# A change to a kernel

A Trainium2 kernel in raw Bass. Each change is traced through the code before it is run; then its result is given, and at the end why.

## The inputs

From the reference program:

~~~python
D_MODEL = 1024
BATCH = 1
SEQ = 2048
DEPTH = 1
DN_HEADS = 4
DN_HEAD_DIM = 128
DN_WIDTH = DN_HEADS * DN_HEAD_DIM
DN_CONV = 5
DN_CHUNK = 64
N_DIR = 2
SWA_Q_HEADS = 8
SWA_KV_HEADS = 2
SWA_HEAD_DIM = 64
SWA_WIDTH = SWA_Q_HEADS * SWA_HEAD_DIM
SWA_KV_WIDTH = SWA_KV_HEADS * SWA_HEAD_DIM
WINDOW = 128
BLOCK = 128
ROPE_THETA = 10000.0
EPS = 1e-6
MIX_WIDTH = DN_WIDTH + SWA_WIDTH
SPLITS = (DN_WIDTH, DN_WIDTH, DN_WIDTH, DN_WIDTH, N_DIR * DN_HEADS, N_DIR * DN_HEADS,
          SWA_WIDTH, SWA_KV_WIDTH, SWA_KV_WIDTH, SWA_WIDTH)
IN_WIDTH = 4 * DN_WIDTH + 2 * N_DIR * DN_HEADS + 2 * SWA_WIDTH + 2 * SWA_KV_WIDTH
CHUNK = 64
N_LEFT_CHUNKS = 8
BAND = (N_LEFT_CHUNKS + 1) * CHUNK
ATT_HEADS = 8
ATT_HEAD_DIM = 64
D_ATT = ATT_HEADS * ATT_HEAD_DIM
D_CONV = D_MODEL // 2
CONV_WIDTH = 3
MAX_REL = 128
N_REL = 2 * MAX_REL + 1
NEG_BIG = -1e30
IN_SIZES = (D_ATT, D_ATT, D_ATT, D_ATT, D_CONV, D_CONV, D_CONV, D_CONV, D_MODEL, D_MODEL)
IN_COLS = sum(IN_SIZES)
def setup_inputs(seed=0):
    out = dict(first_inputs(seed))
    for name, value in second_inputs(seed + 1).items():
        if name != "x":
            out[name + "_2"] = value
    return out
def setup_inputs(seed=0):
    import zlib
    import numpy as np
    out = dict(_drawn_inputs(seed))
    spreads = {}
    factors = {'norm_w': 3.812,
     'dn_out_norm_w': 19.309,
     'swa_q_norm_w': 8.0,
     'swa_k_norm_w': 8.0,
     'swa_sinks': 8.0,
     'rel_bias_2': 64.0,
     'conv_b_2': 64.0,
     'norm_g_2': 8.0,
     'w_att_out_2': 5.694}
    for name, (base, spread) in spreads.items():
        noise = np.random.default_rng([zlib.crc32(name.encode()), seed]).standard_normal(out[name].shape)
        drawn = base * np.exp(spread * noise) if base else spread * noise
        out[name] = __import__('jax').numpy.asarray(drawn.astype(out[name].dtype))
    for name, factor in factors.items():
        out[name] = (out[name] * factor).astype(out[name].dtype)
    return out
~~~

## The kernel

This version passes the check below. Parts that the changes do not touch are left out, as marked.

~~~python
from contextlib import ExitStack
import numpy as np
import concourse.bass as bass
from concourse import mybir
F32 = mybir.dt.float32
F32R = mybir.dt.float32r
BF16 = mybir.dt.bfloat16
I32 = mybir.dt.int32
ALU = mybir.AluOpType
ACT = mybir.ActivationFunctionType
AX_X = mybir.AxisListType.X
P = 128
SEQ = 2048
TILES = SEQ // P
# ... lines 15 to 17 left out
NCOL = 512
# ... lines 19 to 30 left out
HD = 64
# ... lines 32 to 35 left out
HUGE = 3e38
START = 1
# ... lines 38 to 40 left out
        self.nc, self.name, self.stack, self.used, self.last = nc, name, ExitStack(), [], last
# ... lines 42 to 54 left out
    def sb(self, name, shape, dt=F32):
        return self.stack.enter_context(self.nc.sbuf_tensor(f"{self.name}_{name}", shape, dt))
    def ps(self, name, shape):
        return self.stack.enter_context(self.nc.psum_tensor(f"{self.name}_{name}", shape, F32))
    def sem(self, name):
        self.used.append(self.nc.alloc_semaphore(f"{self.name}_{name}"))
        engines = (self.nc.gpsimd, self.nc.scalar, self.nc.vector, self.nc.tensor, self.nc.gpsimd)
        engines[len(self.used) % len(engines)].sem_inc(self.used[-1], START)
        return self.used[-1]
    def sems(self, name, n):
        return [self.sem(f"{name}{i}") for i in range(n)]
# ... lines 66 to 70 left out
        mm = nc.tensor.matmul(out, al, bh, start=False, stop=(last and i == n - 1))
    return mm
def keep_warm(nc, out, warm, n):
    for _ in range(n):
        nc.tensor.matmul(out, warm[:, 0:P], warm[:], start=True, stop=True)
# ... lines 76 to 86 left out
    raw = [c.sb(f"wraw{s}", [P, KT, P]) for s in range(2)]
    whi = [c.sb(f"whi{s}", [P, KT, P], F32R) for s in range(2)]
    wlo = [c.sb(f"wlo{s}", [P, KT, P], F32R) for s in range(2)]
# ... lines 90 to 92 left out
        at = slice(g * NCOL, (g + 1) * NCOL)
        mm = split_products(nc, out[:, at], [(whi[:, k, :], wlo[:, k, :], hi[:, k, at], lo[:, k, at])
                                             for k in range(KT)])
# ... lines 96 to 99 left out
    PAIRS = TILES // 2
    with Ctx(nc, "np", USED) as c:
        S = range(2)
        raw, whi, wlo = weight_tiles(c)
        wrow = c.sb("wrow", [P, DM])
        ident = c.sb("ident", [P, P])
# ... lines 106 to 121 left out
        turned = c.sems("turned", 2)
# ... lines 123 to 300 left out
            def turn(p):
                for e, t, s, at in rows_of(p):
                    pe.wait_ge(xs_ready[s], t // 4 + 1 + START)
                    pe.wait_ge(h_lo[e], p + START)
                    for k in range(KT):
                        part = slice(k * P, (k + 1) * P)
                        mm = nc.tensor.transpose(pt[e][:, part], xb[s][:, part], ident[:])
                    mm.then_inc(turned[e], 1)
# ... lines 309 to 348 left out
        S = range(2)
        raw = [c.sb(f"wraw{s}", [P, 2, WR]) for s in S]
        whi = c.sb("whi", [P, KT, WR], F32R)
        wlo = c.sb("wlo", [P, KT, WR], F32R)
        ob = [c.sb(f"ob{s}", [P, WR]) for s in S]
        ident = c.sb("ident", [P, P])
# ... lines 355 to 382 left out
        normed = c.sems("normed", 2)
# ... lines 384 to 611 left out
        whi = c.sb("whi", [P, KT, WIDTH], F32R)
        wlo = c.sb("wlo", [P, KT, WIDTH], F32R)
        ob = [c.sb(f"ob{s}", [P, WIDTH]) for s in range(2)]
        logits = c.sb("logits", [P, TILES, 2 * GATES])
        tri = c.sb("tri", [P, 3, P])
        bias = c.sb("bias", [P, GATES])
# ... lines 618 to 665 left out
            def store(t):
                sp.wait_ge(copied[t % 2], t // 2 + 1 + START)
                sp.dma_start(out[t], ob[t % 2][:]).then_inc(stored[t % 2], 16)
# ... lines 669 to 786 left out
def delta_scan(nc, consts, z_masks, t1_masks, pack, gates, o, warm):
# ... lines 788 to 795 left out
    with Ctx(nc, "ds", USED) as c:
        ident = c.sb("ident", [P, P])
# ... lines 798 to 803 left out
        gb = [[c.sb(f"gb{d}{b}", [P, GB, 4]) for b in B] for d in D]
# ... lines 805 to 811 left out
        t1 = [c.sb(f"t1{d}", [P, 4, HP]) for d in D]
# ... lines 813 to 819 left out
        ob = [c.sb(f"ob{d}", [P, W]) for d in D]
        state = [c.sb(f"state{d}", [P, 4, P]) for d in D]
        ps = [c.ps(f"ps{d}", [P, 4, W]) for d in D]
# ... lines 823 to 827 left out
        gate_in = [c.sems(f"gate_in{d}", 2) for d in D]
# ... lines 829 to 890 left out
            def load_gates(i, b, d):
                sp.dma_start(gb[d][b][:], gates[d, tile_of(d, i), :, 4 * GA:].rearrange(
                    "p (k h) -> p k h", h=4)).then_inc(gate_in[d][b], 16)
# ... lines 894 to 1000 left out
            def turn(k, b, n, d):
                dve.wait_ge(u_copied[d], k * NL + n + START)
                if d == 0:
                    ins = nc.vector.transpose(tt[d][:], u[d][b][:])
                else:
                    for g in B:
                        ins = nc.vector.transpose(tt[d][side(g, d)], u[d][b][at_half[g]])
                ins.then_inc(tt_done[d], 1)
# ... lines 1009 to 1035 left out
                def turns(n):
                    if more:
                        for d in D:
                            turn(i + 1, 1 - b, n, d)
# ... lines 1040 to 1209 left out
        def _(pe):
# ... lines 1211 to 1231 left out
            def level_u(k, n):
# ... lines 1233 to 1236 left out
                for h in range(4):
                    for d in D:
                        for g in B:
                            rows = side(g, d)
# ... lines 1241 to 1263 left out
            def last_x(k):
# ... lines 1265 to 1267 left out
                for h in range(4):
                    for d in D:
                        near, turned = at_half[d], side(d, d)
# ... lines 1271 to 1370 left out
def gates_rope(nc, raw, first_split, hi, lo, gate_out, consts, rows, norm_row, cos, sin, out, warm):
    NH = 10
    W = NH * HD
# ... lines 1374 to 1376 left out
    PAIRS = TILES // 2
    with Ctx(nc, "gr", USED) as c:
        S = range(2)
        whi = [first_split[0], c.sb("whi1", [P, KT, P], F32R)[:]]
        wlo = [first_split[1], c.sb("wlo1", [P, KT, P], F32R)[:]]
        ob = [c.sb(f"ob{s}", [P, NCOL]) for s in S]
        ident = c.sb("ident", [P, P])
# ... lines 1384 to 1389 left out
        st = [c.sb(f"st{s}", [P, 4, 2, NH]) for s in S]
# ... lines 1391 to 1414 left out
        scaled = c.sems("scaled", 2)
        turned = c.sems("turned", 2)
# ... lines 1417 to 1423 left out
        def _(sp):
# ... lines 1425 to 1438 left out
            def store(u):
                s = u % 2
                sp.wait_ge(copied[s], u // 2 + 1 + START)
                sp.dma_start(gate_out[u // 4, :, (u % 4) * NCOL:(u % 4 + 1) * NCOL], ob[s][:]).then_inc(stored[s], 16)
# ... lines 1443 to 1566 left out
        def _(act):
# ... lines 1568 to 1587 left out
            def copy_turned(t):
                s = t % 2
                act.wait_ge(turned[s], t // 2 + 1 + START)
                act.wait_ge(rope_stored, 16 * t + START)
                nc.scalar.copy(yt[:].rearrange("p a t -> p (a t)"), pt[s][:, 0:5 * P]).then_inc(turn_copied[s], 1)
                act.wait_ge(turn_copied[s], t // 2 + 1 + START)
                act.dma_start(out[t], yt[:]).then_inc(rope_stored, 16)
# ... lines 1595 to 1617 left out
        def _(pe):
            def unit(u):
# ... lines 1620 to 1625 left out
                split_products(nc, pp[s][:], [(whi[n % 2][:, k, :], wlo[n % 2][:, k, :], hi[:, k, at], lo[:, k, at])
                                              for k in range(KT)]).then_inc(product[s], 1)
            def turn(t):
                s = t % 2
                pe.wait_ge(scaled[s], t // 2 + 1 + START)
                pe.wait_ge(turn_copied[s], t // 2 + START)
                for a in range(5):
                    mm = nc.tensor.transpose(pt[s][:, a * P:(a + 1) * P], y[s][:, a, :], ident[:])
                mm.then_inc(turned[s], 1)
            keep_warm(nc, pp[0][:], warm, 4)
            for p in range(PAIRS):
                unit(2 * p)
                if p == 0:
                    pe.wait_ge(const_in, N_CONST + START)
                if p > 0:
                    turn(2 * p - 1)
# ... lines 1642 to 1648 stand in the diff
    first, end, ahead = span
    scale = float(HD) ** -0.5
# ... lines 1651 to 1656 stand in the diff
        sink = c.sb("sink", [P, 2, 8])
# ... lines 1658 to 1666 stand in the diff
        rd = [c.sb(f"rd{half}", [P, 2, P]) for half in S]
# ... lines 1668 to 1685 stand in the diff
        inverted = c.sems("inverted", 2)
        den_inv = c.sems("den_inv", 2)
        spread_done = c.sems("spread_done", 2)
        rd_copied = c.sems("rd_copied", 2)
        normed = c.sems("normed", 2)
        half_done = c.sems("half_done", 2)
        half_gated = c.sem("half_gated")
        if merge:
            merge_in = c.sem("merge_in")
            merge_w_in = c.sem("merge_w_in")
            merge_hi = c.sem("merge_hi")
            merge_lo = c.sem("merge_lo")
        gate_in = c.sems("gate_in", 2)
        stored = c.sems("stored", 2)
        bias_in = c.sems("bias_in", PAIRS)
        if later:
# ... lines 1702 to 1707 left out
            head_eps = c.sems("head_eps", 2)
            head_root = c.sem("head_root")
# ... lines 1710 to 1712 left out
        sinks = sink_rows is not None
        n_const = 1 + 2 * sinks
        bias_parts = 1 if sinks else PAIRS
        LD = load_tile.n_dma
        def wait(eng, sem, count):
            if count > 0:
                eng.wait_ge(sem, count + START)
        def span_of(t):
# ... lines 1721 to 1732 stand in the diff
            sp.dma_start(ident[:], consts[:, C_ID * P:(C_ID + 1) * P]).then_inc(const_in, 16)
            for part in range(bias_parts):
                load_bias(sp, bias, part).then_inc(bias_in[part], 16)
            if sinks:
                for a in range(2):
                    sp.dma_start(sink[:, a, :], sink_rows.to_broadcast([P, 8])).then_inc(const_in, 16)
            if later:
                w_out, delta_o, gate_rows, norm_row, ident_src = later.sources
                for s in S:
                    for d in range(2):
                        sp.dma_start(later.of[s][:, d, :], delta_o[d, s]).then_inc(delta_in[s], 16)
            with sp.Fori(1, TILES) as t:
                sp.wait_ge(tile_in, t * (LD * 16) + START)
                load_tile(sp, t, qr, kr, vr, tile_in)
            if merge:
                sp.dma_start(merge.raw[:, 0:4, :], merge.w_att[0]).then_inc(merge_w_in, 16)
                sp.dma_start(merge.raw[:, 4:8, :], merge.w_conv[0]).then_inc(merge_w_in, 16)
                sp.dma_start(merge.clo[:].bitcast(F32), merge.yconv.rearrange("m p t -> p m t")).then_inc(merge_in, 16)
                sp.wait_ge(merge_w_in, 32 + START)
                sp.wait_ge(merge_in, 16 + START)
            if later:
                sp.dma_start(later.raw[:], w_out).then_inc(raw_in, 16)
                sp.dma_start(later.wrow[:], norm_row.to_broadcast([P, P])).then_inc(row_const_in, 16)
                sp.dma_start(later.ident[:], ident_src[:, C_ID * P:(C_ID + 1) * P]).then_inc(row_const_in, 16)
                for s in S:
                    sp.dma_start(later.gate[s][:], gate_rows[s]).then_inc(row_const_in, 16)
# ... lines 1759 to 1762 left out
        if later:
            @block.gpsimd
            def _(pool):
                for s in S:
                    pool.wait_ge(delta_in[s], 32 + START)
                    of = later.of[s]
                    nc.gpsimd.tensor_tensor(of[:, 0, :], of[:, 0, :], of[:, 1, :], ALU.add).then_inc(both_summed[s], 1)
                    pool.wait_ge(both_summed[s], 1 + START)
# ... lines 1771 to 1849 stand in the diff
                        den_sum[half], 1)
                    dve.wait_ge(den_sum[half], t + 1 + START)
                nc.vector.reciprocal(den[s][:, 3, at], den[s][:, 0, at]).then_inc(inverted[half], 1)
                dve.wait_ge(inverted[half], t + 1 + START)
                wait(dve, spread_done[half], t)
                nc.vector.tensor_copy(rden[half][:].rearrange("p r (g d) -> p (r g) d", g=2),
                                      den[s][:, 3, at].unsqueeze(2).to_broadcast([P, 4, HD])).then_inc(den_inv[half], 1)
# ... lines 1857 to 1865 stand in the diff
                    dve.wait_ge(gate_in[s], 16 * u + 16 + START)
                    dve.wait_ge(half_done[half], t + 1 + START)
                    ins = nc.vector.tensor_tensor(ob[s][:, pair, :], ob[s][:, pair, :], gb[s][:, pair, :], ALU.mult)
                    ins.then_inc(normed[s] if half else half_gated, 1)
                elif half:
                    dve.wait_ge(half_done[half], t + 1 + START)
                    dve.sem_inc(normed[s], 1)
# ... lines 1873 to 1919 stand in the diff
                                     AX_X).then_inc(head_summed[s], 1)
                dve.wait_ge(head_summed[s], 1 + START)
                nc.vector.tensor_scalar(later.st[s][:, 1, :], later.st[s][:, 0, :], 1.0 / P, EPS, ALU.mult,
                                        ALU.add).then_inc(head_eps[s], 1)
            def round_off(i):
# ... lines 1925 to 1959 stand in the diff
                act.wait_ge(sink_diff[half], t + 1 + START)
                nc.scalar.activation(den[s][:, 2, at], den[s][:, 1, at], ACT.Exp).then_inc(sink_exp[half], 1)
# ... lines 1962 to 2015 stand in the diff
            return stack.enter_context(nc.sbuf_tensor(f"ahead_{name}", shape, dt))
        self.sources = w_out, delta_o, gate_rows, norm_row, consts
        self.raw = sb("raw", [P, KT, DM])
        self.whi = sb("whi", [P, KT, DM], F32R)
        self.wlo = sb("wlo", [P, KT, DM], F32R)
        self.of = [sb(f"of{s}", [P, 2, DN_W]) for s in range(2)]
        self.gate = [sb(f"gate{s}", [P, DN_W]) for s in range(2)]
        self.st = [sb(f"st{s}", [P, 4, 4]) for s in range(2)]
        self.wrow = sb("wrow", [P, P])
        self.ident = sb("ident", [P, P])
    PIECES = 16
    def piece(self, tile, i):
        half = slice((i % 2) * NCOL, (i % 2 + 1) * NCOL)
        return tile[:, i // 2, half]
def mix_output(nc, delta_o, sw_fm, gate_rows, gate_fm, ahead, x, out, warm):
    W = DN_W
    with Ctx(nc, "mo", USED) as c:
        S = range(2)
        ident, wrow, whi, wlo = ahead.ident, ahead.wrow, ahead.whi, ahead.wlo
        of, gate, st = ahead.of, ahead.gate, ahead.st
# ... lines 2036 to 2094 left out
        def _(dve):
            def rows(j, t):
# ... lines 2097 to 2175 left out
        def _(pe):
            def turn(j, t):
                i, s, u = of_pair(j, t)
                pe.wait_ge(m["gated"][s], u + 1 + START)
                pe.wait_ge(m["lo_ready"][s], u + START)
                for k in range(4):
                    mm = nc.tensor.transpose(pt[s][:, k * P:(k + 1) * P], mix[s][:, k * P:(k + 1) * P], ident[:])
                mm.then_inc(m["turned"][s], 1)
# ... lines 2184 to 2217 left out
def norm_combine(nc, name, x, norm_row, consts, chi, clo, later, w_first, w_raw, w_split, warm):
    PAIRS = TILES // 2
    with Ctx(nc, name, USED) as c:
        S = range(2)
# ... lines 2222 to 2224 left out
        ident = c.sb("ident", [P, P])
# ... lines 2226 to 2236 left out
        turned = c.sems("turned", 4)
# ... lines 2238 to 2256 left out
        def tile(n, e):
            return (TILES // 2) * (1 - n % 2) + 4 * e + n // 2
# ... lines 2259 to 2288 left out
        def _(act):
            def roots(n):
                q = n % 2
                for e in S:
# ... lines 2293 to 2295 left out
                    nc.scalar.activation(xs[s][:], xb[s][:], ACT.Square,
                                         accum_out=stat[q][:, 0, e:e + 1]).then_inc(sumsq[q], 1)
# ... lines 2298 to 2393 left out
STEPS = 7
# ... lines 2395 to 2401 left out
def project_second(nc, w_tiles, conv_w, consts, chi, clo, later, raw, w_split, qk, v_rows, z, yconv, sig, warm):
    KINDS = second_units()
    NU = len(KINDS)
# ... lines 2405 to 2419 left out
        S = range(2)
        t1 = c.sb("t1", [P, K4W, P])
        t2 = c.sb("t2", [P, K4W, P])
        whi = [w_split[0]] + [c.sb(f"whi{i}", [P, K4W, P], F32R)[:] for i in range(1, STEPS)]
        wlo = [w_split[1]] + [c.sb(f"wlo{i}", [P, K4W, P], F32R)[:] for i in range(1, STEPS)]
# ... lines 2425 to 2428 left out
        ob = [c.sb(f"ob{s}", [P, 2, NCOL]) for s in S]
# ... lines 2430 to 2433 left out
        ident = c.sb("ident", [P, P])
# ... lines 2435 to 2503 left out
            def store(b, u):
                R, j, what = UNITS[u]
                if what in PLAIN:
                    out, first = PLAIN[what]
                    m = 2 * (j - first) + COLS_OF[b]
                    at = slice(R * HALF + ROWS_OF[b] * NCOL, R * HALF + (ROWS_OF[b] + 1) * NCOL)
                    if what == "qk":
                        sp.wait_ge(added[b], u + 1 + START)
                    else:
                        sp.wait_ge(shaped[b], shapes(b, u) + 1 + START)
                    sp.dma_start(out[m, :, at], out_block(b)).then_inc(stored[b], 16)
# ... lines 2515 to 2819 left out
        def sb(name, shape, dt):
            return stack.enter_context(nc.sbuf_tensor(f"merge_{name}", shape, dt))
        self.yconv, self.w_att, self.w_conv = yconv, w_att, w_conv
        self.clo = sb("clo", [P, 4, SEQ], F32R)
        self.raw = sb("raw", [P, 8, P], F32)
        self.whi = sb("whi", [P, 8, P], F32R)
        self.wlo = sb("wlo", [P, 8, P], F32R)
class FinalAhead:
    def __init__(self, nc, stack, w_out):
        self.w_out = w_out
        self.raw = stack.enter_context(nc.sbuf_tensor("final_raw", [P, 3 * KT // 4, DM], F32))
def merge_branches(nc, att_fm, ahead, final, sig, out, warm):
    K4 = 4
    with Ctx(nc, "mb", USED) as c:
        S = range(2)
        G = range(GROUPS)
# ... lines 2836 to 2838 left out
        clo, raw, w_att, w_conv = ahead.clo, ahead.raw, ahead.w_att, ahead.w_conv
        whi = [ahead.whi, c.sb("whi1", [P, 2 * K4, P], F32R)]
        wlo = [ahead.wlo, c.sb("wlo1", [P, 2 * K4, P], F32R)]
# ... lines 2842 to 2995 left out
def final_output(nc, m_fm, ahead, x, norm_row, out, warm):
    with Ctx(nc, "fo", USED) as c:
        S = range(2)
        wrow = c.sb("wrow", [P, DM])
        raw3 = c.sb("raw3", [P, KT // 4, DM])
        whi = c.sb("whi", [P, KT, DM], F32R)
        wlo = c.sb("wlo", [P, KT, DM], F32R)
# ... lines 3003 to 3008 left out
        st = [c.sb(f"st{s}", [P, 4]) for s in S]
# ... lines 3010 to 3019 left out
        raw = [ahead.raw[:, at, :] for at in pieces[:3]] + [raw3[:]]
# ... lines 3021 to 3129 left out
def build(nc, d, out, scratch, stack, stage=lambda name: True):
    proj_fm = scratch("qkv_fm", [DN_TILES, P, SEQ])
    gate_rows = scratch("gate_rows", [TILES, P, 512])
    gate_fm = scratch("gate_fm", [4, P, SEQ])
# ... lines 3134 to 3139 left out
    warm = stack.enter_context(nc.sbuf_tensor("warm", [P, NCOL], BF16))
    if stage("dense1"):
        with nc.sbuf_tensor("h_hi", [P, KT, SEQ], F32R) as hi, nc.sbuf_tensor("h_lo", [P, KT, SEQ], F32R) as lo:
            norm_project(nc, d["x"], d["norm_w"], d["consts"], d["w_fm1"], d["conv1"], hi, lo, proj_fm, warm)
            with nc.sbuf_tensor("gate_raw", [P, KT, 512], F32) as gate_raw:
                rows_prepare(nc, d["w_rows1"], hi, lo, proj_rows, d["consts"], proj_fm, pack, warm, gate_raw[:],
                             d["w_gate1"][0])
                with nc.sbuf_tensor("gate_hi", [P, KT, P], F32R) as gate_hi, \
                        nc.sbuf_tensor("gate_lo", [P, KT, P], F32R) as gate_lo:
# ... lines 3149 to 3155 left out
    with ExitStack() as held:
        ahead = MixAhead(nc, held, d["w_out1"], delta_o, gate_rows, d["dn_norm"], d["consts"])
# ... lines 3158 to 3169 left out
    if stage("dense2"):
        with nc.sbuf_tensor("h2_hi", [P, N_COMB, 4, K4W, P], F32R) as chi, \
                nc.sbuf_tensor("h2_lo", [P, N_COMB, 4, K4W, P], F32R) as clo, \
                nc.sbuf_tensor("w2_raw", [P, 2, 2, K4W, P], F32) as w_raw, \
                nc.sbuf_tensor("w2_hi", [P, K4W, P], F32R) as w_hi, nc.sbuf_tensor("w2_lo", [P, K4W, P], F32R) as w_lo:
# ... lines 3175 to 3179 left out
    with ExitStack() as held:
        merge = MergeAhead(nc, held, yconv_fm, d["w_att2"], d["w_conv2"])
        if stage("ca"):
            chunk_attention(nc, d, qk_fm, v_rows, z_fm, att_fm, merge, warm)
        final = FinalAhead(nc, held, d["w_out2"])
        if stage("merge"):
            merge_branches(nc, att_fm, merge, final, sig_fm, m_fm, warm)
# ... lines 3187 to 3191 left out
def chunk_attention(nc, d, qk_fm, v_rows, z_fm, out, merge, warm):
    def load_tile(sp, t, qr, kr, vr, sem):
        at = bass.ds(t * P, P)
        sp.dma_start(qr[:, :, at], qk_fm[0:4, :, at].rearrange("m p t -> p m t")).then_inc(sem, 16)
        sp.dma_start(kr[:, :, at], qk_fm[4:8, :, at].rearrange("m p t -> p m t")).then_inc(sem, 16)
        sp.dma_start(vr[:, bass.ds(t, 1), :], v_rows[t].unsqueeze(1)).then_inc(sem, 16)
# ... lines 3198 to 3204 stand in the diff
        at = bass.ds(t * P, P)
        sp.dma_start(qr[:, :, at], rope_fm[t, :, 0:4, :]).then_inc(sem, 16)
        sp.dma_start(kr[:, :, at], rope_fm[t, :, 4:5, :]).then_inc(sem, 16)
        sp.dma_start(vr[:, bass.ds(t, 1), :], rows[t, :, SWV_AT:SWV_AT + P].unsqueeze(1)).then_inc(sem, 16)
# ... lines 3209 to 3215 stand in the diff
    w, w2 = a["w_in"][0], a["w_in_2"][0]
    nq = 3 * DN_W
    r = np.arange(P)
    low = r[:, None] <= r[None, :]
    big = np.float32(3e38)
    band = np.concatenate([np.where(r[None, :] >= r[:, None], 0, -big / 16), np.zeros((P, P)),
                           np.where(r[None, :] <= r[:, None], 0, -big / 16)], axis=1)
    consts = np.concatenate([np.eye(P), low, low.T, np.ones((P, P)), np.where(low, 0, -big),
# ... lines 3224 to 3232 left out
    inv_freq = np.float32(10000.0) ** (-np.arange(0, HD, 2, dtype=np.float32) / HD)
# ... lines 3234 to 3292 left out
~~~

## The check

Each version is built for the chip and then run in the instruction-level simulator with its race detector on. The run must end, and the outputs must be finite and agree with the reference within bounds. A version can fail by a data race, a semaphore race, a deadlock, NaN or inf, wrong values, a read of memory that it has not written, or a refusal by the build. The simulator fills memory that was never written with NaN and refuses most reads of bytes that still belong to an earlier tile.

## Change 1, to the kernel above

~~~diff
--- before.py
+++ after.py
@@ -1642,7 +1642,7 @@
                 unit(2 * p + 1)
                 turn(2 * p)
             turn(TILES - 1)
-def attention(nc, name, warm, n_warm, consts, load_tile, n_kt, bias_of, bias_shape, load_bias, sink_rows, lanes, shapes, span, out,
+def attention(nc, name, warm, n_warm, consts, load_tile, n_kt, bias_of, bias_shape, load_bias, sink_rows, lanes, shapes, span, deep, out,
               later=None, gate_fm=None, merge=None):
     key_tile, value_at = lanes
     nq, nk_tiles, vw = shapes
@@ -1651,6 +1651,11 @@
     S = range(2)
     G = range(2)
     PAIRS = 4
+    SLOTS = range(2 * deep)
+    GROUPS_OF = PAIRS // deep
+    NQ = TILES * GROUPS_OF
+    HALF_OF = 2 // deep
+    kp = n_kt * P
     with Ctx(nc, name, USED) as c:
         ident = c.sb("ident", [P, P])
         bias = c.sb("bias", bias_shape)
@@ -1658,9 +1663,9 @@
         qr = c.sb("qr", [P, nq, SEQ])
         kr = c.sb("kr", [P, nk_tiles, SEQ])
         vr = c.sb("vr", [P, TILES, vw])
-        neg = [c.sb(f"neg{g}", [P, n_kt * P]) for g in G]
-        pr = [[c.sb(f"pr{r}{g}", [P, n_kt * P]) for g in G] for r in S]
-        prt = [[c.sb(f"prt{r}{g}", [P, n_kt * P]) for g in G] for r in S]
+        neg = [c.sb(f"neg{k}", [P, kp]) for k in SLOTS]
+        pr = [[c.sb(f"pr{r}{k}", [P, kp]) for k in SLOTS] for r in S]
+        prt = [c.sb(f"prt{r}", [P, 2 * deep, kp]) for r in S]
         nmx = [c.sb(f"nmx{s}", [P, 8]) for s in S]
         den = [c.sb(f"den{s}", [P, 4, 8]) for s in S]
         rden = [c.sb(f"rden{half}", [P, 2, P]) for half in S]
@@ -1668,18 +1673,20 @@
         ob = [c.sb(f"ob{s}", [P, PAIRS, P]) for s in S]
         gb = [c.sb(f"gb{s}", [P, PAIRS, P]) for s in S] if gate_fm is not None else None
         bank = 512 if n_kt * P <= 512 else 1024
-        s_ps = [c.ps(f"s{g}", [P, bank]) for g in G]
-        t_ps = c.ps("t", [P, 1024])
-        o_ps = [c.ps(f"o{half}", [P, 4, P]) for half in S]
+        s_ps = [c.ps(f"s{k}", [P, bank]) for k in SLOTS]
+        t_ps = [c.ps(f"t{b}", [P, 4, P]) for b in range(3)]
+        o_ps = c.ps("o", [P, 4, P])
         const_in = c.sem("const_in")
         tile_in = c.sem("tile_in")
         scaled = c.sem("scaled")
-        scored = c.sems("scored", 2)
-        max_done = c.sems("max_done", 2)
-        exp_done = c.sems("exp_done", 2)
-        turned = c.sems("turned", 2)
-        pt_copied = c.sems("pt_copied", 2)
-        weighed = c.sems("weighed", 2)
+        scored = c.sems("scored", 2 * deep)
+        max_done = c.sems("max_done", 2 * deep)
+        exp_done = c.sems("exp_done", 2 * deep)
+        last_turned = c.sem("last_turned")
+        last_copied = c.sem("last_copied")
+        turned = c.sems("turned", 2 * deep)
+        pt_copied = c.sems("pt_copied", 2 * deep)
+        weighed = c.sems("weighed", 2 * deep)
         sink_diff = c.sems("sink_diff", 2)
         sink_exp = c.sems("sink_exp", 2)
         den_sum = c.sems("den_sum", 2)
@@ -1721,12 +1728,16 @@
             lo = max(0, t + ahead + 1 - n_kt)
             n = min(TILES, t + ahead + 1) - lo
             return t, t // 2, t % 2, lo, n, (n_kt - (t + ahead + 1 - lo)) * P
-        def program(tile, flush):
-            for t in range(TILES):
-                tile(span_of(t - 1) if t else None, span_of(t))
-            flush(span_of(TILES - 1))
-        def lagged(before, now, m, lag):
-            return (now, m - lag) if m >= lag else (before, m - lag + PAIRS)
+        def group(q):
+            return span_of(q // GROUPS_OF), deep * (q % GROUPS_OF)
+        def half_ending(q):
+            return (span_of(q // GROUPS_OF), (q % GROUPS_OF) // HALF_OF) if 0 <= q < NQ and (q + 1) % HALF_OF == 0 else None
+        def bank_of(q, k):
+            return k if n_kt > 4 else (2 * deep * q + k) % 3
+        def bank_before(q, k):
+            return (q - 1, k) if n_kt > 4 else divmod(2 * deep * q + k - 3, 2 * deep)
+        def last_tiles(q):
+            return max(0, q + 1 - GROUPS_OF * (4 - ahead)) if n_kt > 4 else 0
         @block.sync
         def _(sp):
             load_tile(sp, 0, qr, kr, vr, tile_in)
@@ -1771,79 +1782,81 @@
                     nc.gpsimd.tensor_tensor(of[:, 1, :], of[:, 0, :], of[:, 0, :], ALU.mult).then_inc(both_squared[s], 1)
         @block.tensor
         def _(pe):
-            keep_warm(nc, t_ps[:, 0:NCOL], warm, n_warm)
+            keep_warm(nc, t_ps[0][:].rearrange("p a q -> p (a q)"), warm, n_warm)
             pe.wait_ge(const_in, 16 * n_const + START)
-            def scores(now, m):
-                t, u, s, lo, n, b0 = now
-                M = PAIRS * t + m
-                if m == 0:
+            def scores(q):
+                (t, u, s, lo, n, b0), m0 = group(q)
+                if m0 == 0:
                     pe.wait_ge(tile_in, LD * 16 * min(TILES, t + ahead + 1) + START)
-                for g in G:
-                    wait(pe, max_done[g], M)
-                for a in range(0, n * P, 512):
-                    w = min(512, n * P - a)
+                for p in range(deep):
                     for g in G:
-                        rows = slice(HD * g, HD * g + HD)
-                        mm = nc.tensor.matmul(s_ps[g][:, a:a + w], qr[rows, m, t * P:(t + 1) * P],
-                                              kr[rows, key_tile(m), lo * P + a:lo * P + a + w], start=True, stop=True)
-                        if a + w == n * P:
-                            mm.then_inc(scored[g], 1)
-            def turn(now, m, g):
-                t, u, s, lo, n, b0 = now
-                M = PAIRS * t + m
-                pe.wait_ge(exp_done[g], M + 1 + START)
-                wait(pe, pt_copied[1 - g], M + g)
-                for a in range(n):
-                    mm = nc.tensor.transpose(t_ps[:, a * P:(a + 1) * P], pr[m % 2][g][:, a * P:(a + 1) * P], ident[:])
-                mm.then_inc(turned[g], 1)
-            def values(now, m):
-                t, u, s, lo, n, b0 = now
-                M = PAIRS * t + m
-                half = m // 2
-                for g in G:
-                    pe.wait_ge(pt_copied[g], M + 1 + START)
-                if m % 2 == 0:
-                    wait(pe, half_done[half], t)
-                for a in range(n):
+                        wait(pe, max_done[2 * p + g], q)
+                    m = m0 + p
+                    for a in range(0, n * P, 512):
+                        w = min(512, n * P - a)
+                        for g in G:
+                            rows = slice(HD * g, HD * g + HD)
+                            mm = nc.tensor.matmul(s_ps[2 * p + g][:, a:a + w], qr[rows, m, t * P:(t + 1) * P],
+                                                  kr[rows, key_tile(m), lo * P + a:lo * P + a + w], start=True, stop=True)
+                            if a + w == n * P:
+                                mm.then_inc(scored[2 * p + g], 1)
+            def turns(q):
+                (t, u, s, lo, n, b0), m0 = group(q)
+                for k in SLOTS:
+                    pe.wait_ge(exp_done[k], q + 1 + START)
+                    q1, k1 = bank_before(q, k)
+                    wait(pe, pt_copied[k1], q1 + 1)
+                    for a in range(min(n, 4)):
+                        mm = nc.tensor.transpose(t_ps[bank_of(q, k)][:, a, :], pr[q % 2][k][:, a * P:(a + 1) * P], ident[:])
+                    mm.then_inc(turned[k], 1)
+                if n > 4:
+                    wait(pe, last_copied, last_tiles(q) - 1)
+                    for k in SLOTS:
+                        mm = nc.tensor.transpose(t_ps[2][:, k, :], pr[q % 2][k][:, 4 * P:5 * P], ident[:])
+                    mm.then_inc(last_turned, 1)
+            def values(q):
+                (t, u, s, lo, n, b0), m0 = group(q)
+                half = m0 // 2
+                if half_ending(q):
+                    pe.wait_ge(rd_copied[half], t + 1 + START)
+                if m0 % 2 == 0:
+                    wait(pe, half_done[1 - half], t + half)
+                if n > 4:
+                    pe.wait_ge(last_copied, last_tiles(q) + START)
+                for p in range(deep):
                     for g in G:
-                        v0 = value_at(m, g)
-                        mm = nc.tensor.matmul(o_ps[half][HD * g:HD * g + HD, m % 2, :], vr[:, lo + a, v0:v0 + HD],
-                                              prt[m % 2][g][:, a * P:(a + 1) * P], start=(a == 0), stop=(a == n - 1))
-                        if a == n - 1:
-                            mm.then_inc(weighed[g], 1)
+                        pe.wait_ge(pt_copied[2 * p + g], q + 1 + START)
+                    for a in range(n):
+                        for g in G:
+                            k = 2 * p + g
+                            v0 = value_at(m0 + p, g)
+                            mm = nc.tensor.matmul(o_ps[HD * g:HD * g + HD, (m0 + p) % 2, :], vr[:, lo + a, v0:v0 + HD],
+                                                  prt[q % 2][:, k, a * P:(a + 1) * P], start=(a == 0), stop=(a == n - 1))
+                            if a == n - 1:
+                                mm.then_inc(weighed[k], 1)
             def spread(now, half):
                 t, u, s, lo, n, b0 = now
                 pe.wait_ge(den_inv[half], t + 1 + START)
+                wait(pe, half_done[1 - half], t + half)
                 for r in range(2):
-                    mm = nc.tensor.transpose(o_ps[half][:, 2 + r, :], rden[half][:, r, :], ident[:])
+                    mm = nc.tensor.transpose(o_ps[:, 2 + r, :], rden[half][:, r, :], ident[:])
                 mm.then_inc(spread_done[half], 1)
-            def behind(before, now, m):
-                t1, m1 = lagged(before, now, m, 1)
-                t2, m2 = lagged(before, now, m, 2)
-                if t1:
-                    turn(t1, m1, 0)
-                if t2:
-                    values(t2, m2)
-                if t1:
-                    turn(t1, m1, 1)
-                if t2 and m2 % 2:
-                    spread(t2, m2 // 2)
-            def tile(before, now):
-                for m in range(PAIRS):
-                    scores(now, m)
-                    behind(before, now, m)
-            def flush(last):
-                behind(last, None, 0)
-                values(last, PAIRS - 1)
-                spread(last, 1)
-            program(tile, flush)
+            for q in range(NQ + 2):
+                if q < NQ:
+                    scores(q)
+                if half_ending(q - 2):
+                    spread(*half_ending(q - 2))
+                if 1 <= q <= NQ:
+                    turns(q - 1)
+                if q >= 2:
+                    values(q - 2)
         @block.vector
         def _(dve):
             def denominators(now, half):
                 t, u, s, lo, n, b0 = now
                 at = slice(4 * half, 4 * half + 4)
-                for g in G:
-                    dve.wait_ge(exp_done[g], PAIRS * t + 2 * half + 2 + START)
+                for k in SLOTS:
+                    dve.wait_ge(exp_done[k], (GROUPS_OF * t + HALF_OF * (half + 1)) + START)
                 if sinks:
                     dve.wait_ge(sink_exp[half], t + 1 + START)
                     nc.vector.tensor_tensor(den[s][:, 0, at], den[s][:, 0, at], den[s][:, 2, at], ALU.add).then_inc(
@@ -1857,9 +1870,11 @@
             def finish(now, half):
                 t, u, s, lo, n, b0 = now
                 dve.wait_ge(rd_copied[half], t + 1 + START)
+                for k in SLOTS:
+                    dve.wait_ge(weighed[k], (GROUPS_OF * t + HALF_OF * (half + 1)) + START)
                 if half == 0:
                     wait(dve, stored[s], 16 * u)
-                nc.vector.tensor_tensor(ob[s][:, 2 * half:2 * half + 2, :], o_ps[half][:, 0:2, :], rd[half][:],
+                nc.vector.tensor_tensor(ob[s][:, 2 * half:2 * half + 2, :], o_ps[:, 0:2, :], rd[half][:],
                                         ALU.mult).then_inc(half_done[half], 1)
                 if gb is not None:
                     pair = slice(2 * half, 2 * half + 2)
@@ -1873,47 +1888,34 @@
             def sink_minus_max(now, half):
                 t, u, s, lo, n, b0 = now
                 at = slice(4 * half, 4 * half + 4)
-                for g in G:
-                    dve.wait_ge(max_done[g], PAIRS * t + 2 * half + 2 + START)
+                for k in SLOTS:
+                    dve.wait_ge(max_done[k], (GROUPS_OF * t + HALF_OF * (half + 1)) + START)
                 nc.vector.tensor_tensor(den[s][:, 1, at], nmx[s][:, at], sink[:, 0, at], ALU.add).then_inc(
                     sink_diff[half], 1)
-            def tile(before, now):
-                t, u, s, lo, n, b0 = now
-                for m in range(PAIRS):
-                    if before is None and not sinks:
-                        dve.wait_ge(bias_in[m], 16 + START)
-                        pair = slice(2 * m, 2 * m + 2)
-                        nc.vector.tensor_scalar(bias[:, pair, :], bias[:, pair, :], 1.0 / scale, None, ALU.mult).then_inc(
-                            scaled, 1)
-                        dve.wait_ge(scaled, m + 1 + START)
-                    for g in G:
-                        h = 2 * m + g
-                        M = PAIRS * t + m
-                        dve.wait_ge(scored[g], M + 1 + START)
-                        wait(dve, exp_done[g], M)
-                        nc.vector.tensor_tensor_reduce(neg[g][:, 0:n * P], s_ps[g][:, 0:n * P],
-                                                       bias_of(bias, h)[:, b0:b0 + n * P], -scale,
-                                                       sink[:, 1, h:h + 1] if sinks else HUGE, ALU.add, ALU.min,
-                                                       nmx[s][:, h:h + 1]).then_inc(max_done[g], 1)
-                        if h == 1 and before:
-                            finish(before, 0)
-                            denominators(before, 1)
-                        if h == 3 and sinks:
-                            sink_minus_max(now, 0)
-                        if h == 5:
-                            denominators(now, 0)
-                        if merge and t == 13 and h == 2:
-                            dve.wait_ge(merge_hi, 1 + START)
-                            nc.vector.tensor_tensor(merge.wlo[:], merge.raw[:], merge.whi[:].bitcast(F32),
-                                                    ALU.subtract).then_inc(merge_lo, 1)
-                        if h == 7 and before:
-                            finish(before, 1)
-                        if h == 7 and sinks:
-                            sink_minus_max(now, 1)
-                        if later and t in (2, 3) and h == 4:
-                            head_squares(t - 2)
-                        if later and t >= 8 and h in (2, 6):
-                            round_off(2 * (t - 8) + h // 4)
+            def scale_bias(m):
+                dve.wait_ge(bias_in[m], 16 + START)
+                pair = slice(2 * m, 2 * m + 2)
+                nc.vector.tensor_scalar(bias[:, pair, :], bias[:, pair, :], 1.0 / scale, None, ALU.mult).then_inc(
+                    scaled, 1)
+                dve.wait_ge(scaled, m + 1 + START)
+            def add_and_max(q, k):
+                (t, u, s, lo, n, b0), m0 = group(q)
+                h = 2 * m0 + k
+                dve.wait_ge(scored[k], q + 1 + START)
+                wait(dve, exp_done[k], q)
+                nc.vector.tensor_tensor_reduce(neg[k][:, 0:n * P], s_ps[k][:, 0:n * P],
+                                               bias_of(bias, h)[:, b0:b0 + n * P], -scale,
+                                               sink[:, 1, h:h + 1] if sinks else HUGE, ALU.add, ALU.min,
+                                               nmx[s][:, h:h + 1]).then_inc(max_done[k], 1)
+            def beside(t, h):
+                if merge and t == 13 and h == 2:
+                    dve.wait_ge(merge_hi, 1 + START)
+                    nc.vector.tensor_tensor(merge.wlo[:], merge.raw[:], merge.whi[:].bitcast(F32),
+                                            ALU.subtract).then_inc(merge_lo, 1)
+                if later and t in (2, 3) and h == 4:
+                    head_squares(t - 2)
+                if later and t >= 8 and h in (2, 6):
+                    round_off(2 * (t - 8) + h // 4)
             def head_squares(s):
                 dve.wait_ge(both_squared[s], 1 + START)
                 nc.vector.reduce_sum(later.st[s][:, 0, :], later.of[s][:, 1, :].rearrange("p (h d) -> p h d", h=4),
@@ -1925,35 +1927,50 @@
                 dve.wait_ge(raw_hi, i + 1 + START)
                 nc.vector.tensor_tensor(later.piece(later.wlo, i), later.piece(later.raw, i),
                                         later.piece(later.whi, i).bitcast(F32), ALU.subtract).then_inc(raw_lo, 1)
-            def flush(last):
-                finish(last, 0)
-                denominators(last, 1)
-                finish(last, 1)
             if sinks:
                 dve.wait_ge(const_in, 16 * n_const + START)
                 nc.vector.tensor_scalar(sink[:, 1, :], sink[:, 1, :], -1.0, None, ALU.mult).then_inc(scaled, 1)
                 dve.wait_ge(scaled, 1 + START)
                 dve.wait_ge(bias_in[0], 16 + START)
-            program(tile, flush)
+            for q in range(NQ + 3):
+                if q < GROUPS_OF and not sinks:
+                    scale_bias(q)
+                if half_ending(q - 3):
+                    finish(*half_ending(q - 3))
+                for k in SLOTS:
+                    if q < NQ:
+                        add_and_max(q, k)
+                    if k == 1 and half_ending(q - 1):
+                        denominators(*half_ending(q - 1))
+                    if q < NQ:
+                        beside(q // GROUPS_OF, 2 * deep * (q % GROUPS_OF) + k)
+                if sinks and half_ending(q):
+                    sink_minus_max(*half_ending(q))
         @block.scalar
         def _(act):
             act.wait_ge(const_in, 16 * n_const + START)
-            def exponent(now, m, g):
-                t, u, s, lo, n, b0 = now
-                M = PAIRS * t + m
-                h = 2 * m + g
-                act.wait_ge(max_done[g], M + 1 + START)
-                wait(act, turned[g], M - 1)
-                if h == 0:
-                    wait(act, normed[s], u)
-                nc.scalar.activation(pr[m % 2][g][:, 0:n * P], neg[g][:, 0:n * P], ACT.Exp, bias=nmx[s][:, h:h + 1],
-                                     scale=-1.0, accum_out=den[s][:, 0, h:h + 1]).then_inc(exp_done[g], 1)
-            def copy_turned(now, m, g):
-                t, u, s, lo, n, b0 = now
-                M = PAIRS * t + m
-                act.wait_ge(turned[g], M + 1 + START)
-                wait(act, weighed[g], M - 1)
-                nc.scalar.copy(prt[m % 2][g][:, 0:n * P], t_ps[:, 0:n * P]).then_inc(pt_copied[g], 1)
+            def exponent(q, k):
+                (t, u, s, lo, n, b0), m0 = group(q)
+                h = 2 * m0 + k
+                act.wait_ge(max_done[k], q + 1 + START)
+                wait(act, turned[k], q - 1)
+                wait(act, last_turned, last_tiles(q - 2))
+                if h % 4 == 0:
+                    wait(act, den_inv[h // 4], t - 1)
+                nc.scalar.activation(pr[q % 2][k][:, 0:n * P], neg[k][:, 0:n * P], ACT.Exp, bias=nmx[s][:, h:h + 1],
+                                     scale=-1.0, accum_out=den[s][:, 0, h:h + 1]).then_inc(exp_done[k], 1)
+            def copy_turned(q, k):
+                (t, u, s, lo, n, b0), m0 = group(q)
+                act.wait_ge(turned[k], q + 1 + START)
+                wait(act, weighed[k], q - 1)
+                w = min(n, 4)
+                nc.scalar.copy(prt[q % 2][:, k, 0:w * P].rearrange("p (a q) -> p a q", a=w),
+                               t_ps[bank_of(q, k)][:, 0:w, :]).then_inc(pt_copied[k], 1)
+            def copy_last(q):
+                act.wait_ge(last_turned, last_tiles(q) + START)
+                for k in SLOTS:
+                    wait(act, weighed[k], q - 1)
+                nc.scalar.copy(prt[q % 2][:, :, 4 * P:5 * P], t_ps[2][:, 0:2 * deep, :]).then_inc(last_copied, 1)
             def sink_exponent(now, half):
                 t, u, s, lo, n, b0 = now
                 at = slice(4 * half, 4 * half + 4)
@@ -1962,54 +1979,47 @@
             def copy_spread(now, half):
                 t, u, s, lo, n, b0 = now
                 act.wait_ge(spread_done[half], t + 1 + START)
-                nc.scalar.copy(rd[half][:], o_ps[half][:, 2:4, :]).then_inc(rd_copied[half], 1)
+                nc.scalar.copy(rd[half][:], o_ps[:, 2:4, :]).then_inc(rd_copied[half], 1)
             def store(now):
                 t, u, s, lo, n, b0 = now
                 act.wait_ge(normed[s], u + 1 + START)
                 act.dma_start(out[:, :, t * P:(t + 1) * P].rearrange("m p t -> p m t"), ob[s][:]).then_inc(
                     stored[s], 16)
-            def tile(before, now):
-                for m in range(PAIRS):
-                    which, mm = lagged(before, now, m, 1)
-                    if m == 0 and before:
-                        copy_spread(before, 0)
-                    if m == 2 and before:
-                        copy_spread(before, 1)
-                    for g in G:
-                        if which:
-                            copy_turned(which, mm, g)
-                        exponent(now, m, g)
-                        if m == 0 and g == 0 and gb is not None:
-                            t, u, s = now[0:3]
-                            act.dma_start(gb[s][:], gate_fm[:, :, t * P:(t + 1) * P].rearrange("m p t -> p m t")).then_inc(
-                                gate_in[s], 16)
-                        if m == 0 and g == 0 and sinks and before:
-                            sink_exponent(before, 1)
-                        if merge and now[0] == 12 and m == 2 and g == 1:
-                            act.wait_ge(merge_w_in, 32 + START)
-                            nc.scalar.copy(merge.whi[:], merge.raw[:]).then_inc(merge_hi, 1)
-                        if m == 2 and g == 0 and sinks:
-                            sink_exponent(now, 0)
-                    if m == 3 and before:
-                        store(before)
-                    if later and 7 <= now[0] < 15 and m in (1, 3):
-                        round_raw(2 * (now[0] - 7) + m // 2)
+            def load_gates(t):
+                s = t % 2
+                wait(act, normed[s], t // 2)
+                act.dma_start(gb[s][:], gate_fm[:, :, t * P:(t + 1) * P].rearrange("m p t -> p m t")).then_inc(gate_in[s], 16)
+            def beside(t, h):
+                if merge and t == 12 and h == 5:
+                    act.wait_ge(merge_w_in, 32 + START)
+                    nc.scalar.copy(merge.whi[:], merge.raw[:]).then_inc(merge_hi, 1)
+                if later and 7 <= t < 15 and h in (3, 7):
+                    round_raw(2 * (t - 7) + h // 4)
             def round_raw(i):
                 act.wait_ge(raw_in, 16 + START)
                 nc.scalar.copy(later.piece(later.whi, i), later.piece(later.raw, i)).then_inc(raw_hi, 1)
-            def flush(last):
-                copy_spread(last, 0)
-                for g in G:
-                    copy_turned(last, PAIRS - 1, g)
-                if sinks:
-                    sink_exponent(last, 1)
-                copy_spread(last, 1)
-                store(last)
-                if later:
-                    for s in S:
-                        act.wait_ge(head_eps[s], 1 + START)
-                        nc.scalar.activation(later.st[s][:, 2, :], later.st[s][:, 1, :], ACT.Sqrt).then_inc(head_root, 1)
-            program(tile, flush)
+            for q in range(NQ + 3):
+                if q < NQ and q % GROUPS_OF == 0 and gb is not None:
+                    load_gates(q // GROUPS_OF)
+                for k in SLOTS:
+                    if q < NQ:
+                        exponent(q, k)
+                    if k == 0 and half_ending(q - 2):
+                        copy_spread(*half_ending(q - 2))
+                    if 1 <= q <= NQ:
+                        copy_turned(q - 1, k)
+                    if q < NQ:
+                        beside(q // GROUPS_OF, 2 * deep * (q % GROUPS_OF) + k)
+                if 1 <= q <= NQ and last_tiles(q - 1) > last_tiles(q - 2):
+                    copy_last(q - 1)
+                if sinks and half_ending(q):
+                    sink_exponent(*half_ending(q))
+                if half_ending(q - 3) and half_ending(q - 3)[1]:
+                    store(half_ending(q - 3)[0])
+            if later:
+                for s in S:
+                    act.wait_ge(head_eps[s], 1 + START)
+                    nc.scalar.activation(later.st[s][:, 2, :], later.st[s][:, 1, :], ACT.Sqrt).then_inc(head_root, 1)
 class MixAhead:
     def __init__(self, nc, stack, w_out, delta_o, gate_rows, norm_row, consts):
         def sb(name, shape, dt=F32):
@@ -3198,7 +3208,7 @@
     load_tile.n_dma = 3
     attention(nc, "ca", warm, 8, d["consts"], load_tile, 5, lambda bias, h: bias[:, h, :], [P, 8, 5 * P],
               lambda sp, bias, m: sp.dma_start(bias[:, 2 * m:2 * m + 2, :], d["rel_bias"][:, 2 * m:2 * m + 2, :]), None,
-              (lambda m: m, lambda m, g: HD * (2 * m + g)), (4, 4, 512), (5, TILES - 1, 0), out,
+              (lambda m: m, lambda m, g: HD * (2 * m + g)), (4, 4, 512), (5, TILES - 1, 0), 1, out,
               gate_fm=z_fm, merge=merge)
 def window_attention(nc, d, rope_fm, rows, out, later, warm):
     def load_tile(sp, t, qr, kr, vr, sem):
@@ -3209,7 +3219,7 @@
     load_tile.n_dma = 3
     attention(nc, "wa", warm, 16, d["consts"], load_tile, 3, lambda bias, h: bias, [P, 3 * P],
               lambda sp, bias, m: sp.dma_start(bias[:], d["consts"][:, C_BAND * P:(C_BAND + 3) * P]), d["sinks"],
-              (lambda m: 0, lambda m, g: HD * g), (4, 1, P), (2, TILES - 2, 1), out,
+              (lambda m: 0, lambda m, g: HD * g), (4, 1, P), (2, TILES - 2, 1), 2, out,
               later)
 def host_layout(inputs):
     a = {k: np.asarray(v) for k, v in inputs.items()}
~~~

### Trace

**1. Hunks in order.**
- `attention` gains `deep`, with `SLOTS`, `GROUPS_OF`, `NQ`, `HALF_OF` and `kp`.
- `neg` and `pr` get one tile per slot. `prt` becomes two tiles of `[P, 2*deep, kp]`.
- PSUM becomes `s_ps` per slot, three `t_ps` banks and one `o_ps`.
- `scored`, `max_done`, `exp_done`, `turned`, `pt_copied` and `weighed` become per-slot. `last_turned` and `last_copied` are new.
- `program` and `lagged` give way to `group`, `half_ending`, `bank_of`, `bank_before` and `last_tiles`.
- PE, DVE and ACT are rewritten as loops over q, with side work in `beside`. `normed` leaves `exponent`, and `load_gates` takes it over.
- The callers pass deep 1 (ca) and deep 2 (wa).

**2. Space.** In ca, `n_kt` is 5, so `bank` is 1024 floats, two PSUM banks. Two slots give 4, plus 3 for `t_ps` and 1 for `o_ps`: 8. In wa, four one-bank slots plus 3 plus 1 is also 8. The PSUM limit is 8 banks. SBUF in wa: `neg`, `pr` and `prt` are 4+8+8 = 20 pieces of 1536 B, 30720 B. With qr 32768, kr 8192, vr 8192, the ahead tiles about 112 KB and some 11 KB of small tiles, the total is near 203 KB of about 212,800 B. Both fit. Ca keeps its SBUF sizes.

**3. Index arithmetic.** In ca, `GROUPS_OF`=4, `HALF_OF`=2, `NQ`=64. Half ends fall at e=4t+2half+1, and the `weighed` wait `GROUPS_OF * t + HALF_OF * (half + 1)` is e+1. In wa the numbers are 2, 1, 32, with e=2t+half and a wait of e+1 again. Last trips: PE reaches `values(NQ-1)` at q=NQ+1, DVE `finish(NQ-1)` at NQ+2, and ACT's last `store` is at NQ+2. No group is dropped.

**4. Transpose banks in wa.** Slot k of group q has number 4q+k and bank that number mod 3. `divmod(4q+k-3, 4)` gives (q-1,1), (q-1,2), (q-1,3), (q,0) for k=0..3, which are the prior users of the same bank. `wait(pe, pt_copied[k1], q1 + 1)` waits for ACT's read of that user. At q=0 the first three have q1=-1 and are skipped; k=3 waits for (0,0), a real copy. Can PE and ACT meet in one bank? That wait holds PE off until the copy is complete.

**5. Transpose banks in ca.** Banks 0 and 1 belong to the slots, and `bank_before` is (q-1,k). Bank 2 takes only the fifth key tile. `n` is 5 from t=4, so q=16 is the first, and `last_tiles(16)` = 16+1-16 = 1; `last_tiles(63)` = 48. `turns` waits `last_copied` at `last_tiles(q) - 1`, the previous copy. `values` waits the current one before reading `prt[q % 2][:, k, 4P:5P]`, and `copy_last` writes just those columns. Those bytes are written in time.

**6. Is `pr` or `prt` overwritten too early?** `exponent(q)` rewrites `pr[q % 2]`, last used by q-2. It waits `turned[k]` at q-1 and `last_turned` at `last_tiles(q - 2)`, which cover both kinds of transpose. `copy_turned(q)` and `copy_last(q)` wait `weighed[k]` at q-1, meaning q-2's matmuls are complete. `neg` and `nmx` are held by `wait(dve, exp_done[k], q)`; `s_ps` by `wait(pe, max_done[2 * p + g], q)`. All reuse distances match two buffers or one.

**7. The shared `o_ps` bank.** The Trainium skill's PSUM page says two engines in one bank and quadrant at once is a collision even at disjoint columns, so every pair matters.
- `spread` writes columns 2 and 3. Before it comes `wait(pe, half_done[1 - half], t + half)`, so the previous DVE read is over: for half 0 count t of `half_done[1]`, for half 1 count t+1 of `half_done[0]`.
- ACT reads in `copy_spread` after `spread_done`. PE's next write to the bank is `values(e)`, which first does `pe.wait_ge(rd_copied[half], t + 1 + START)`. Only `turns` stands between, in other banks.
- DVE's `finish` waits `weighed` for every slot at e+1 and `rd_copied`. PE's next write, `values(e+1)`, has m0 even and waits `half_done` of the finished half.
- In ca, `values(e-1)` precedes `spread(e)` on PE, and ACT reads only after `spread_done`.
No overlap is left.

**8. Could a `start=True` destroy a sum?** The PSUM page says `first_mm` clears bits, not data, over the bank and written quadrants. The two interleaved groups of one p use rows 0-63 and 64-127, different quadrants. Each finishes all its `a` before the next p, m or spread. Cleared bits under finished data cost nothing.

**9. Statistics and denominators.** The removed `wait(act, normed[s], u)` guarded `den[s]`. It is replaced by `wait(act, den_inv[h // 4], t - 1)` at h=0 and h=4, so `denominators(t-2)` has read the same `den[s]`. The sink's column 2 is written later on ACT, after the same wait. `rden` is held by `spread_done[half]` at t. `rd[half]` is rewritten after `spread_done` of t+1, and PE waited `half_done[half]` of t on the way there. `gb[s]` is held by `load_gates`'s `normed[s]` at t//2; `ob[s]` by `stored[s]` at 16u.

**10. Is there a wait cycle?** Taking wa at trip q:
- PE's `scores(q)` needs DVE's trip q-1. DVE's `finish(q-3)` needs PE and ACT of trip q-1, and `add_and_max(q, k)` then needs only `scores(q)` and ACT's trip q-1.
- `spread(q-2)` needs `denominators(q-2)`, on DVE in trip q-1, and `finish(q-3)`, at the head of DVE's trip q.
- ACT does `exponent(q, 0)`, then `copy_spread(q-2)`, whose producer stands before `turns(q-1)` on PE. `copy_turned(q-1, 0)` follows, and frees slot 3's bank in `turns`.
- `values(q-2)` needs that `copy_spread`, already ahead on ACT.
- `sink_exponent(q)` needs the end of DVE's trip q, which asks nothing of ACT's trip q.
In ca the half distance is two trips, which is looser, and `copy_last(q-1)` stands after its `turns(q-1)` producers. No cycle appears.

**11. Side work and bias.** `scale_bias(q)` runs for q=0..3 in ca, scaling pair q just before use, with `scaled` waited at m+1. `beside` meets h=2 and h=5 in ca and h=2, 3, 4, 6, 7 in wa, since h=2*deep*(q % GROUPS_OF)+k covers 0..7. `round_off(i)` falls one tile after `round_raw(i)`, and `merge_hi` is produced at t=12 for use at t=13.

**12. Operands.** DVE's `finish` takes one PSUM input, and the ACT copies have matching `[P, w, P]` views. The score matmuls of the two row tiles write different `s_ps` tensors. Wa adds fourteen semaphores and ca two; how many remain allocated from other stages is in left-out lines.

**13. Weighing.** No step leaves a fault. The riskiest new access is the single `o_ps` bank shared by PE, ACT and DVE; `pe.wait_ge(rd_copied[half], t + 1 + START)` and the `half_done[1 - half]` waits close it. The forecast is a pass, with the unseen semaphore budget as residual doubt.

Verdict before the run: it passes the check (chance of passing: 87 in 100).

### Result

The version passed the check.

## Why change 1 passed

A near version failed with a data race:

~~~text
PsumBankConflict: PSUM bank conflict (core 0): Activation READ(wa_t) and the earlier PE WRITE(wa_t) both use PSUM bank 4, partitions 0-31, and nothing orders them: the earlier instruction is PE instruction #7204 and engine Activation is only synchronized with PE instructions through #7203.
Prior Instruction I-15528 :  PE Matmult wait:S[wa_exp_done1]>=2 out=[dt.float32@wa_t_set+384:[[1536, 128], [1, 128]]] in=[dt.float32@wa_ident_set:[[128, 128], [1, 128]], dt.float32@wa_pr01_set:[[384, 128], [1, 128]]] start_tensor_calc=True stop_tensor_calc=True is_transpose=True tile_size=(128, 128) tile_position=(0, 0) 
[cut]
~~~

From that version to this one (the hunks that bear on the fault; 10 others are left out):

~~~diff
--- before.py
+++ after.py
@@ -1675,7 +1675,6 @@
         bank = 512 if n_kt * P <= 512 else 1024
         s_ps = [c.ps(f"s{k}", [P, bank]) for k in SLOTS]
-        t_ps = c.ps("t", [P, 1536])
+        t_ps = [c.ps(f"t{b}", [P, 4, P]) for b in range(3)]
         o_ps = c.ps("o", [P, 4, P])
-        spread_ps = t_ps[:, 1280:1536].rearrange("p (r q) -> p r q", r=2) if deep == 1 else o_ps[:, 2:4, :]
         const_in = c.sem("const_in")
         tile_in = c.sem("tile_in")
@@ -1732,6 +1733,10 @@
         def half_ending(q):
             return (span_of(q // GROUPS_OF), (q % GROUPS_OF) // HALF_OF) if 0 <= q < NQ and (q + 1) % HALF_OF == 0 else None
-        def values_at(m):
-            return o_ps[:, m if deep == 1 else m % 2, :]
+        def bank_of(q, k):
+            return k if n_kt > 4 else (2 * deep * q + k) % 3
+        def bank_before(q, k):
+            return (q - 1, k) if n_kt > 4 else divmod(2 * deep * q + k - 3, 2 * deep)
+        def last_tiles(q):
+            return max(0, q + 1 - GROUPS_OF * (4 - ahead)) if n_kt > 4 else 0
         @block.sync
         def _(sp):
@@ -1800,16 +1805,23 @@
                 for k in SLOTS:
                     pe.wait_ge(exp_done[k], q + 1 + START)
-                    wait(pe, pt_copied[k], q)
-                    for a in range(n):
-                        mm = nc.tensor.transpose(t_ps[:, k * kp + a * P:k * kp + (a + 1) * P],
-                                                 pr[q % 2][k][:, a * P:(a + 1) * P], ident[:])
+                    q1, k1 = bank_before(q, k)
+                    wait(pe, pt_copied[k1], q1 + 1)
+                    for a in range(min(n, 4)):
+                        mm = nc.tensor.transpose(t_ps[bank_of(q, k)][:, a, :], pr[q % 2][k][:, a * P:(a + 1) * P], ident[:])
                     mm.then_inc(turned[k], 1)
+                if n > 4:
+                    wait(pe, last_copied, last_tiles(q) - 1)
+                    for k in SLOTS:
+                        mm = nc.tensor.transpose(t_ps[2][:, k, :], pr[q % 2][k][:, 4 * P:5 * P], ident[:])
+                    mm.then_inc(last_turned, 1)
             def values(q):
                 (t, u, s, lo, n, b0), m0 = group(q)
                 half = m0 // 2
-                if deep == 2:
+                if half_ending(q):
+                    pe.wait_ge(rd_copied[half], t + 1 + START)
+                if m0 % 2 == 0:
                     wait(pe, half_done[1 - half], t + half)
-                elif m0 % 2 == 0:
-                    wait(pe, half_done[half], t)
+                if n > 4:
+                    pe.wait_ge(last_copied, last_tiles(q) + START)
                 for p in range(deep):
                     for g in G:
@@ -1954,5 +1964,12 @@
                 act.wait_ge(turned[k], q + 1 + START)
                 wait(act, weighed[k], q - 1)
-                nc.scalar.copy(prt[q % 2][k][:, 0:n * P], t_ps[:, k * kp:k * kp + n * P]).then_inc(pt_copied[k], 1)
+                w = min(n, 4)
+                nc.scalar.copy(prt[q % 2][:, k, 0:w * P].rearrange("p (a q) -> p a q", a=w),
+                               t_ps[bank_of(q, k)][:, 0:w, :]).then_inc(pt_copied[k], 1)
+            def copy_last(q):
+                act.wait_ge(last_turned, last_tiles(q) + START)
+                for k in SLOTS:
+                    wait(act, weighed[k], q - 1)
+                nc.scalar.copy(prt[q % 2][:, :, 4 * P:5 * P], t_ps[2][:, 0:2 * deep, :]).then_inc(last_copied, 1)
             def sink_exponent(now, half):
                 t, u, s, lo, n, b0 = now
~~~

The easiest place to break is the transpose staging in PSUM, where PE writes and ACT reads for every slot. The Trainium skill's PSUM page gives the rule: two engines in one bank and quadrant at once collide, even at disjoint columns. The message applies it to the bank.

In the near version `t_ps` was one `[P, 1536]` tensor with slot k at `k * kp`. In wa `kp` is 384 and a bank holds 512 fp32, so slot 0 takes columns 0-383 and slot 1's first transpose takes 384-511 of the same bank. `turns` waited only for its own slot, `wait(pe, pt_copied[k], q)`, which is skipped at q=0. The message names this pair: PE #7204 writes `wa_t+384` after `wa_exp_done1>=2` (q=0, plus `START`), while ACT's read, ordered only through #7203, uses bank 4.

This version gives each slot a whole bank, `bank_of(q, k)`. PE waits for the bank's previous user: `q1, k1 = bank_before(q, k)` and `wait(pe, pt_copied[k1], q1 + 1)`. In wa slots 0 to 2 wait for (q-1,1), (q-1,2), (q-1,3) and slot 3 for (q,0). In ca the fifth tile has bank 2, guarded by `last_copied`. The near version's ca offsets (640 columns per slot) also straddle banks; that fault is not run.

The trace in hindsight. The forecast was right. Step 4 decided it: its recounted bank sequence and `pt_copied[k1]` wait close exactly the pair the near version failed on; step 5 does it for ca's third bank.

Step 7 is false for wa in "PE's next write, `values(e+1)`": there every group ends a half, so `spread(e+1)` comes first on PE. Its own `wait(pe, half_done[1 - half], t + half)` orders it, as that step's first bullet says, so the conclusion stands. Step 1 undercounts `pr`: it gets two tiles per slot, eight in wa, as step 2 counts them.

The pass settles step 12's doubt on semaphores, which rested on left-out lines, and step 2's SBUF total, whose tile lines are printed but whose sizes `KT`, `DM` and `DN_W` are set in left-out lines. It settles nothing about a chip.

To carry over. When a change packs several slots into one PSUM tensor or rotates slots over banks, compute each slot's bank from its offset and the 512-fp32 bank size, then check that the writer waits for the other engine's last access to that bank, not merely to its own slot.
